# A change to a kernel

A Trainium2 kernel in Tile. Each change is traced through the code before it is run; then its result is given, and at the end why.

## The inputs

From the reference program:

~~~python
D_MODEL = 1024
BATCH = 1
SEQ = 128
DEPTH = 1
DEC_BATCH = 1
DEC_SEQ = 512
PAST_LEN = 256
GRID_W = 64
HEAD_DIM = 64
MIX_A = D_MODEL // 2
MIX_B = D_MODEL // 4
MIX_C = D_MODEL - MIX_A - MIX_B
N_HEADS_A = MIX_A // (2 * HEAD_DIM)
KEY_DIM_B = HEAD_DIM
VAL_DIM_B = HEAD_DIM
N_HEADS_B = MIX_B // VAL_DIM_B
N_HEADS_C = MIX_C // HEAD_DIM
N_KV_C = N_HEADS_C // 2
GQA_GROUP = N_HEADS_C // N_KV_C
D_FF = 4 * D_MODEL
Q_BLOCK = 128
CHUNK = 64
ROPE_THETA = 10000.0
ROPE_AXIS_PAIRS = HEAD_DIM // 4
ALPHA = (2 * DEPTH) ** 0.25
BETA = (8 * DEPTH) ** -0.25
LN_EPS = 1e-6
RMS_EPS = 1e-6
F_MIN = 1e-6
PROJ_SIZES = (MIX_A, MIX_A, MIX_A,
              N_HEADS_B * KEY_DIM_B, N_HEADS_B * KEY_DIM_B,
              N_HEADS_B * KEY_DIM_B,
              N_HEADS_B * VAL_DIM_B, N_HEADS_B * VAL_DIM_B,
              MIX_C, N_KV_C * HEAD_DIM, N_KV_C * HEAD_DIM)
N_IN = sum(PROJ_SIZES)
kernel_name = 'hybrid_diffusion_diffattn_hgrn2_gqa_step'
~~~

## The kernel

This version passes the check below. Parts that the changes do not touch are left out, as marked.

~~~python
import itertools
import math
from contextlib import ExitStack
import numpy as np
import concourse.bass as bass
import concourse.tile as tile
from concourse import mybir
from concourse._compat import with_exitstack
F32 = mybir.dt.float32
F32R = mybir.dt.float32r
U8 = mybir.dt.uint8
AF = mybir.ActivationFunctionType
ALU = mybir.AluOpType
AX = mybir.AxisListType
PSUM = bass.MemoryType.PSUM
P = 128
D = 1024
NK = D // P
NTOK = 640
NT = NTOK // P
NLAT = 512
NPAST = 256
NKEY = NLAT + NPAST
NKC = NKEY // P
HD = 64
NHA = 4
NHB = 4
DFF = 4 * D
NF = DFF // P
HALF = NTOK // 2
ALPHA = 2.0 ** 0.25
LAM_INIT = 0.8 - 0.6 * math.exp(0.0)
EPS = 1e-6
F_MIN = 1e-6
LN_FLOOR = 1e-19
X_FLOOR = -40.0
QSCALE = HD ** -0.5
CH = 64
NCH = NTOK // CH
LEVELS = (32, 16, 8)
GROUPS = ((0, 2), (2, 3))
GMAX = 3 * P
NWS = 5
NWR = 2
COL_QA, COL_KA, COL_VA = 0, 512, 1024
COL_QB, COL_FF, COL_FB, COL_IB = 1536, 1792, 2048, 2304
COL_C = 2816
def f32(ap):
    return ap.bitcast(F32)
@with_exitstack
def hybrid_layer_kernel(ctx: ExitStack, tc: tile.TileContext, T):
    nc = tc.nc
    V, A, G, PE = nc.vector, nc.scalar, nc.gpsimd, nc.tensor
    A.preload_act_table_set("natural_log_exp_and_others")
    const = ctx.enter_context(tc.tile_pool(name="const", bufs=1))
    wp = ctx.enter_context(tc.tile_pool(name="wp", bufs=NWS))
    def ctile(name, shape, dtype=F32):
        return const.tile(shape, dtype, tag=name, name=name)
    ident = ctile("ident", [P, P])
    sel = ctile("sel", [P, 2 * P])
    g1rows = ctile("g1rows", [P, 2 * P])
# ... lines 62 to 67 left out
    def split(hi, lo, src):
        A.copy(hi, src)
        V.tensor_tensor(lo, src, f32(hi), op=ALU.subtract)
    def wslots(name, src, cols, kper, row0=0, nslot=None, queue=None):
        n = sum(w for _, w in cols)
        nslot = nslot or NK // kper
        out = []
        for s in range(nslot):
            raw = wp.tile([P, kper * n], F32, tag="wr", name=f"{name}_r{s}", bufs=NWR)
            lo = wp.tile([P, kper * n], F32R, tag="wl", name=f"{name}_l{s}", bufs=NWS)
            hi = wp.tile([P, kper * n], F32R, tag="wh", name=f"{name}_h{s}", bufs=NWS)
            lv = lo.rearrange("p (k n) -> p k n", n=n)
            rv = raw.rearrange("p (k n) -> p k n", n=n)
            off = 0
            r0 = row0 + s * kper * P
            for c0, w in cols:
                (queue or nc.sync).dma_start(
                    rv[:, :, off : off + w],
                    src[r0 : r0 + kper * P, c0 : c0 + w].rearrange("(k p) n -> p k n", p=P),
                )
                off += w
            split(hi, lo, raw)
            hv = hi.rearrange("p (k n) -> p k n", n=n)
            for k in range(kper):
                out.append((hv[:, k, :], lv[:, k, :]))
        return out
    def mm3(ps, s, m, start, stop):
        PE.matmul(ps, s[0], m[0], start=start, stop=False)
        PE.matmul(ps, s[0], m[1], start=False, stop=False)
        PE.matmul(ps, s[1], m[0], start=False, stop=stop)
    def xcols(k, c0, n):
        return (xh[:, k, c0 : c0 + n], xl[:, k, c0 : c0 + n])
    cs = ctile("cs", [P, NK, P], F32R)
    def ada_rows(pool_ps, r, name, parts, bias=None):
        n = 2 * P
        if bias is not None:
            nc.gpsimd.dma_start(r[4:5, :], T["b_ada"][:, bias : bias + n])
        ps = pool_ps(name)
        for k in range(NK):
            PE.matmul(ps[:, :n], cs[:, k, :], parts[k][0], start=(k == 0), stop=False)
            PE.matmul(ps[:, :n], cs[:, k, :], parts[k][1], start=False, stop=(k == NK - 1))
        A.copy(r[0:4, :], ps[0:4, :n])
        return r
# ... lines 111 to 113 left out
    sc2 = ctile("sc2", [P, NK, 2])
    sh2 = ctile("sh2", [P, NK, 2])
# ... lines 116 to 118 left out
    mixed_pool = big.enter_context(tc.tile_pool(name="mixp", bufs=1))
    mixed = mixed_pool.tile([P, NK, NTOK], F32, tag="mixed", name="mixed")
# ... lines 121 to 125 left out
    NXT, NMISC = 2, 1
    pp = startps.enter_context(tc.tile_pool(name="startps", bufs=1, space=PSUM, reuse_waits="tile"))
    def fb_cols(*heads):
        return [(c + h * HD, HD) for h in heads for c in (COL_FF, COL_FB)]
    with ExitStack() as sctx:
        sp = sctx.enter_context(tc.tile_pool(name="startsb", bufs=1, reuse_waits="tile"))
        crow = sp.tile([32, P], F32, tag="crow", name="crow")
        rows = sp.tile([37, P], F32, tag="rows", name="rows")
# ... lines 134 to 139 left out
        zc = sp.tile([P, NK * P], F32, tag="zc", name="zc")
        G.memset(zc, 0.0)
        ps0 = pp.tile([P, 512], F32, tag="misc", name="ps_rows", bufs=NMISC)
        PE.transpose(ps0[:, 0:32], crow, ident[0:32, 0:32])
        b1c = sp.tile([P, 16], F32, tag="b1c", name="b1c")
        V.tensor_copy(b1c, ps0[:, 16:32])
        sil = sp.tile([P, 16], F32, tag="sil", name="sil")
        sg = sp.tile([P, 16], F32, tag="sg", name="sg")
# ... lines 148 to 155 left out
        def ada_load(j):
            parts = []
            for s in range(2):
                raw = sp.tile([P, 4, 2, P], F32, tag="adar0", name=f"adaw{j}_{s}", bufs=8)
                lo = sp.tile([P, 4, 2, P], F32R, tag="adal", name=f"adal{j}_{s}", bufs=4)
                hi = sp.tile([P, 4, 2, P], F32R, tag="adah", name=f"adah{j}_{s}", bufs=4)
# ... lines 162 to 168 left out
        def x_load(j):
            x_j = sp.tile([P, NT, P], F32, tag="x", name=f"x{j}", bufs=4)
            csl = slice(j * P, (j + 1) * P)
            nc.sync.dma_start(x_j[:, 0, :], T["x_prompt"][:, csl])
            nc.sync.dma_start(x_j[:, 1:NT, :], T["x_sample"][:, csl].rearrange("(t p) n -> p t n", p=P))
            return x_j
        ahead = 3
        LAG = 2
# ... lines 177 to 180 left out
        acc = [pp.tile([P, 512], F32, tag=f"acc{t}", name=f"acc{t}") for t in range(3)]
        w01 = []
        def first_gemm(j):
            for i in range(2):
                h, l = w01[j][0][:, i * P : (i + 1) * P], w01[j][1][:, i * P : (i + 1) * P]
                for st, mv, first, last in ((h, xh, True, False), (h, xl, False, False), (l, xh, False, True)):
                    PE.matmul(acc[i], st, mv[:, j, 0:512], start=first and j == 0, stop=last and j == NK - 1)
                    PE.matmul(acc[2][:, i * P : (i + 1) * P], st, mv[:, j, 512:NTOK],
                              start=first and j == 0 and i == 0, stop=last and j == NK - 1 and i == 1,
                              skip_group_check=True)
        for j in range(NK):
# ... lines 192 to 197 left out
            if j == 2:
# ... lines 199 to 204 left out
                mf = sp.tile([P, 4 * CH], F32, tag="mf", name="mf")
                nc.gpsimd.dma_start(mf, T["k_masks"])
                G.tensor_copy(masks.rearrange("p a b -> p (a b)"), mf)
            if j == 6:
                ps1 = pp.tile([P, 512], F32, tag="misc", name="ps_rows1", bufs=NMISC)
# ... lines 210 to 217 left out
            r = ada_rows(lambda nm: pp.tile([P, 512], F32, tag="ada", name=f"psada_{nm}", bufs=2),
                         sp.tile([4, 2 * P], F32, tag="adar", name=f"adar{j}", bufs=2),
                         f"s{j}", parts)
            px = pp.tile([P, 512], F32, tag="xt", name=f"psx{j}", bufs=NXT)
            for t in range(1, NT):
                PE.transpose(px[:, (t - 1) * P : t * P], x_j[:, t, :], ident)
            pm = pp.tile([P, 512], F32, tag="misc", name=f"psm{j}", bufs=NMISC)
# ... lines 225 to 229 left out
            xm = sp.tile([P, NTOK], F32, tag="xm", name=f"xm{j}", bufs=2)
# ... lines 231 to 237 left out
    p1 = big.enter_context(tc.tile_pool(name="p1", bufs=1, reuse_waits="tile"))
    def ps_mm(name):
        return pps.tile([P, 512], F32, tag="mm", name=name, bufs=2)
    def ps_o(name):
        return pps.tile([P, 512], F32, tag="o", name=name, bufs=2)
    def ps_s(name):
        return pps.tile([P, 1024], F32, tag="s", name=name, bufs=2)
    def p1t(tag, shape, dtype=F32, bufs=1, name=None):
        return p1.tile(shape, dtype, tag=tag, name=name or tag, bufs=bufs)
    def b_tile(h):
        return mixed[:, 5, :] if h == 2 else p1t(("b_b0", "b_b1", "", "u3")[h], [P, NTOK], name=f"b_b{h}")
# ... lines 249 to 256 left out
    pps = big.enter_context(tc.tile_pool(name="p1ps", bufs=2, space=PSUM, reuse_waits="tile"))
# ... lines 258 to 297 left out
    def fm_gemm(ps, wk, c0, a):
        sl = slice(a * HALF, (a + 1) * HALF)
        for k in range(NK):
            mm3(ps[:, 0:HALF], (wk[k][0][:, c0 : c0 + P], wk[k][1][:, c0 : c0 + P]), (xh[:, k, sl], xl[:, k, sl]),
                k == 0, k == NK - 1)
    def sigmoid_(t):
        A.activation(t, t, AF.Exp, scale=-1.0)
        A.activation(t, t, AF.Ln, bias=one)
        A.activation(t, t, AF.Exp, scale=-1.0)
    def gates(h):
        x = b = bb[h]
        k = mixed[:, 4, :] if h == 2 else p1t(("b_k0", "b_k1", "", "ao")[h], [P, NTOK], name=f"b_k{h}")
        sigmoid_(x)
        V.tensor_scalar(x, x, lbt[:, 4, h : h + 1], lbt[:, 3, h : h + 1], op0=ALU.mult, op1=ALU.add)
        V.tensor_scalar_max(x, x, F_MIN)
        V.tensor_scalar(k, x, -1.0, 1.0, op0=ALU.mult, op1=ALU.add)
        A.activation(x, x, AF.Ln)
        V.tensor_tensor_scan(b[0:HD], scanm[0:HD], x[0:HD], 0.0, op0=ALU.mult, op1=ALU.add)
        V.tensor_tensor_scan(b[HD:P, ::-1], scanm[HD:P], x[HD:P, ::-1], 0.0, op0=ALU.mult, op1=ALU.add)
        bk[h] = k
    def fm_half(name, wk, c0, a, evac):
        ps = ps_mm(f"ps{name}{a}")
        fm_gemm(ps, wk, c0, a)
        evac(slice(a * HALF, (a + 1) * HALF), ps[:, 0:HALF])
    def fb_gemm(h, wk, c0):
        bb[h] = b_tile(h)
        for a in range(2):
            fm_half(f"fb{h}", wk, c0, a, lambda sl, ps: V.tensor_scalar_max(bb[h][:, sl], ps, X_FLOOR))
    def q1_gemm(wk, c0):
        bq[1] = p1t("u5", [P, NTOK], name="b_q1")
        for a in range(2):
            fm_half("q1", wk, c0, a, lambda sl, ps: A.copy(bq[1][:, sl], ps))
    def q_silu(j):
        q = bq[j]
        t = p1t("a_vh", [P, NTOK], name=f"b_qs{j}")
        V.tensor_scalar_max(t, q, X_FLOOR)
        sigmoid_(t)
        V.tensor_tensor(q, q, t, op=ALU.mult)
    def tok_gemm(name, c0, dst, eng):
        wk = wslots(f"w{name}", T["w_in"], ((c0, 256),), 4)
        for t in range(NT):
            ps = ps_mm(f"ps{name}{t}")
            for k in range(NK):
                mm3(ps[:, 0:256], xcols(k, t * P, P), wk[k], k == 0, k == NK - 1)
            eng(dst[:, t, :], ps[:, 0:256])
    lq, lk = {}, {}
    for i, L in enumerate(LEVELS):
        lqk = p1t(("u0", "u1", "u2")[i], [P, 2, GMAX], name=f"b_lqk{L}")
        G.memset(lqk, 0.0)
        lq[L], lk[L] = lqk[:, 0, :], lqk[:, 1, :]
    def mrep(i, n):
        return masks[:, i : i + 1, :].to_broadcast([P, n, CH])
    F, R = slice(0, HD), slice(HD, P)
# ... lines 351 to 354 left out
    def b_scores(h):
# ... lines 356 to 360 left out
        A.copy(q[R], src)
        att = p1t(("a_kd1", "u7")[h % 2], [P, NT, CH], name=f"b_att{h}")
        qhat = p1t(("a_kl", "u8")[h % 2], [P, NTOK], name=f"b_qh{h}")
        dec = p1t("b_dec", [P, NCH], bufs=2, name=f"b_dec{h}")
# ... lines 365 to 374 left out
        for p0, npair in GROUPS:
# ... lines 376 to 380 left out
            qv, kv, bv = q[:, sl], k[:, sl], b[:, sl]
            kq = p1t(("a_vl", "u9")[h % 2], [P, 2, GMAX], name=f"b_kq{h}{p0}")
            kh, q8 = kq[:, 0, :], kq[:, 1, :]
            b3 = bv.rearrange("p (c t) -> p c t", t=CH)
# ... lines 385 to 390 left out
            for c in range(npair):
                PE.transpose(pt[:, c * P : (c + 1) * P], kh[:, c * P : (c + 1) * P], ident)
            kht = p1t("b_kht", [P, GMAX], bufs=2, name=f"b_kht{h}{p0}")
            A.copy(kht[:, 0:n], pt[:, 0:n])
            khts.append(kht)
            def blocks(dst, kt, qt, w, first, rows_=slice(0, P)):
                for i in range(n // w):
                    o = i * w % P
                    tc_ = slice(i * w, (i + 1) * w)
                    c0 = i * w // P * CH + i * w % CH
                    PE.matmul(dst[o : o + w, c0 : c0 + w], kt[rows_, tc_], qt[rows_, tc_],
                              start=first, stop=True, skip_group_check=True)
            def vw(ps):
                return ps[:, 0 : npair * CH].rearrange("p (c t) -> p c t", t=CH)
            ps1 = ps_s(f"pslv{h}{p0}")
            pl, p8, pd = ps1[:, 0:512], ps1[:, 512:768], ps1[:, 768:1024]
            for L in LEVELS:
                dt = p1t("tmp", [P, GMAX], bufs=3, name=f"b_d{h}{p0}{L}")
                d3 = dt[:, 0:n].rearrange("p (m l) -> p m l", l=2 * L)
                b3 = bv.rearrange("p (m l) -> p m l", l=2 * L)
                V.tensor_tensor(d3, b3, b3[:, :, L : L + 1].to_broadcast([P, n // (2 * L), 2 * L]), op=ALU.subtract)
                A.activation(dt[:, 0:n], dt[:, 0:n], AF.Abs)
                A.activation(dt[:, 0:n], dt[:, 0:n], AF.Exp, scale=-1.0)
                for r, src, dst, lo in ((F, k, lk[L], 0), (F, q, lq[L], L), (R, q, lq[L], 0), (R, k, lk[L], L)):
                    V.tensor_tensor(
                        dst[r, 0:n].rearrange("p (m l) -> p m l", l=2 * L)[:, :, lo : lo + L],
                        src[r, sl].rearrange("p (m l) -> p m l", l=2 * L)[:, :, lo : lo + L],
                        d3[r, :, lo : lo + L], op=ALU.mult)
                if L == 8:
                    blocks(p8, lk[L], lq[L], CH, True)
                else:
                    blocks(pl, lk[L], lq[L], 2 * L, L == 32)
            A.copy(av, vw(pl))
            V.copy_predicated(av, mrep(0, npair), vw(p8))
            d8 = p1t("tmp", [P, GMAX], bufs=3, name=f"b_d8{h}{p0}")
            k8 = p1t("tmp", [P, GMAX], bufs=3, name=f"b_k8{h}{p0}")
            d3 = d8[:, 0:n].rearrange("p (m l) -> p m l", l=8)
            b3 = bv.rearrange("p (m l) -> p m l", l=8)
# ... lines 429 to 440 left out
        return hc, att, qhat, dec, st, stn, khts
    def b_state(h, parts):
        hc, att, qhat, dec, st, stn, khts = parts
        pu = ps_s(f"psu{h}").rearrange("p (e c) -> p e c", e=2)
        for (p0, npair), kht in zip(GROUPS, khts):
            for c in range(npair):
                for e in range(2):
                    r = slice(e * CH, (e + 1) * CH)
                    PE.matmul(pu[:, e, (p0 + c) * HD : (p0 + c + 1) * HD], kht[r, c * P : (c + 1) * P],
                              ib[r, p0 + c, hc], start=True, stop=True)
        def u(r, c):
            return pu[r, c % 2, c // 2 * HD : (c // 2 + 1) * HD]
        def step(r, dst, c):
            V.scalar_tensor_tensor(dst, st[r, c, :], dec[r, c : c + 1], u(r, c), op0=ALU.mult, op1=ALU.add)
        A.copy(st[F, 1, :], u(F, 0))
        A.copy(st[R, 0, :], u(R, 1))
        for c in range(2, NCH - 1):
            step(F, st[F, c + 1, :], c)
            step(R, st[R, NCH - c, :], NCH + 1 - c)
        step(F, stn[F], 1)
        step(R, stn[R], 0)
        nc.gpsimd.dma_start(T["new_state_fwd"][h], stn[F, :])
        nc.gpsimd.dma_start(T["new_state_bwd"][h], stn[R, :])
    def b_out(h, parts):
        hc, att, qhat, dec, st, stn, khts = parts
        po = ps_s(f"psob{h}").rearrange("p (e c) -> p e c", e=2)
        for c in range(NCH):
            e, pr = c % 2, c // 2
            r = slice(e * CH, (e + 1) * CH)
            d = po[r, e, pr * HD : (pr + 1) * HD]
            PE.matmul(d, att[r, pr, :], ib[r, pr, hc], start=True, stop=False)
            PE.matmul(d, qhat[:, c * CH : (c + 1) * CH], st[:, c, :], start=False, stop=True)
        for e in range(2):
            r = slice(e * CH, (e + 1) * CH)
            A.copy(ob[r, :, hc], po[r, e, 0 : NT * HD].rearrange("p (t v) -> p t v", v=HD))
    def b_final():
        n = NT * 256
        o4 = ob.rearrange("p t (h v) -> p (t h) v", v=HD)
        o1 = ob.rearrange("p t v -> p (t v)")
        g1 = gb.rearrange("p t v -> p (t v)")
        sq = mixed[:, 0:2, :].rearrange("p a b -> p (a b)")
        ss = p1t("b_ss", [P, NT * NHB])
        A.activation(sq, o1, AF.Square)
        V.tensor_reduce(ss, sq.rearrange("p (g v) -> p g v", v=HD), axis=AX.X, op=ALU.add)
        A.activation(ss, ss, AF.Ln, scale=1.0 / HD, bias=eps)
        A.activation(ss, ss, AF.Exp, scale=-0.5)
        V.tensor_tensor(o4, o4, ss.rearrange("p (g o) -> p g o", o=1).to_broadcast([P, NT * NHB, HD]), op=ALU.mult)
        V.tensor_tensor(o4, o4, gng.rearrange("p (o v) -> p o v", o=1).to_broadcast([P, NT * NHB, HD]), op=ALU.mult)
        V.tensor_scalar_max(sq, g1, X_FLOOR)
        sigmoid_(sq)
        V.tensor_tensor(sq, sq, g1, op=ALU.mult)
        V.tensor_tensor(o1, o1, sq, op=ALU.mult)
        for i in range(2):
            pt = ps_s(f"psbt{i}")
            for t in range(NT):
                PE.transpose(pt[:, t * P : (t + 1) * P], ob[:, t, i * P : (i + 1) * P], ident)
            A.copy(mixed[:, blk[4 + i], :], pt[:, 0:NTOK])
    def rope(dst, src, tmp, t, nh):
        def br(tab):
            return tab[:, t : t + 1, :].to_broadcast([P, nh, HD])
        V.tensor_tensor(dst.rearrange("p (h d) -> p h d", d=HD), src.rearrange("p (h d) -> p h d", d=HD),
                        br(rope_c), op=ALU.mult)
        V.tensor_tensor(tmp.rearrange("p (h i two) -> p h i two", h=nh, two=2),
                        src.rearrange("p (h i two) -> p h i two", h=nh, two=2)[:, :, :, ::-1],
                        rope_s[:, t : t + 1, :].rearrange("p o (i two) -> p o i two", two=2).to_broadcast([P, nh, 32, 2]),
                        op=ALU.mult)
        V.tensor_tensor(dst, dst, tmp, op=ALU.add)
    class Grp:
        pass
    def new_grp(name, par, ck, cv):
        g = Grp()
        g.name = name
        g.par = par
        g.src = (ck, cv)
        g.z = []
        return g
    def cache(g):
        kv = p1t(("u11", "b_xs")[g.par], [P, 2, 2, P], name=f"ckv{g.name}")
        g.ck, g.cv = kv[:, 0], kv[:, 1]
        for dst, src in zip((g.ck, g.cv), g.src):
            nc.gpsimd.dma_start(dst, src.rearrange("(c p) n -> p c n", p=P))
    def z_tile(g, t):
        if t == 0:
            return p1t("a_zc", [P, 512], bufs=2, name=f"z{g.name}0")
        if g.par:
            return p1t(f"u{6 + t}", [P, 512], name=f"z{g.name}{t}")
        return p1t("a_z", [P, 512], bufs=4, name=f"z{g.name}{t}")
    def vals(g, c, c0, n):
        if c < 4:
            return g.z[1 + c][:, g.vcol + c0 : g.vcol + c0 + n]
        return g.cv[:, c - 4, c0 : c0 + n]
    def keys(g):
        tags = (("a_kd0", "a_kd1", "a_kl"), ("a_vh", "a_vl", "u3"))[g.par]
        g.kd = [p1t(tags[m], [P, NKEY], F32R, name=f"kd{m}{g.name}") for m in range(2)]
        g.kl = p1t(tags[2], [P, NKEY], F32R, name=f"kl{g.name}")
        for lo, n, srcs in ((0, NLAT, [z[:, g.kcol : g.kcol + P] for z in g.z[1:]]),
                            (NLAT, NPAST, [g.ck[:, 0, :], g.ck[:, 1, :]])):
            pk = ps_o(f"psk{g.name}{lo}")
            for i, s in enumerate(srcs):
                PE.transpose(pk[:, i * P : (i + 1) * P], s, ident)
            for m in range(2):
                r = slice(m * HD, (m + 1) * HD)
                for r2 in (slice(0, HD), slice(HD, P)):
                    A.copy(g.kd[m][r2, lo : lo + n], pk[r, 0:n])
                V.tensor_tensor(g.kl[r, lo : lo + n], pk[r, 0:n], f32(g.kd[m][r, lo : lo + n]), op=ALU.subtract)
    def queries(g, pairs):
        g.q = {}
        for j, (col, ms) in enumerate(pairs):
            pq = ps_o(f"psq{g.name}{j}")
            for i in range(4):
                PE.transpose(pq[:, i * P : (i + 1) * P], g.z[1 + i][:, col : col + P], ident)
            for hf, (tag, m) in enumerate(ms):
                qt = p1t(("a_q0", "a_q1", "b_k0", "b_k1")[tag], [P, NLAT], F32R, name=f"q{g.name}{tag}")
                src = pq[hf * HD : (hf + 1) * HD, :]
                rh = slice(m * HD, (m + 1) * HD)
                rl = slice((1 - m) * HD, (2 - m) * HD)
                A.mul(qt[rh], src, QSCALE)
                V.scalar_tensor_tensor(qt[rl], src, QSCALE, f32(qt[rh]), op0=ALU.mult, op1=ALU.subtract)
                g.q[tag] = (qt, m)
    def ctx_qk(g, qcols, kcol):
        g.cqk = p1t("tmp", [P, 3, P], bufs=3, name=f"cqk{g.name}")
        pc = ps_o(f"psc{g.name}")
        n = len(qcols)
        for i, c in enumerate(list(qcols) + [kcol]):
            PE.transpose(pc[:, i * P : (i + 1) * P], g.z[0][:, c : c + P], ident)
        A.mul(g.cqk[:, 0:n, :].rearrange("p a b -> p (a b)"), pc[:, 0 : n * P], QSCALE)
        A.copy(g.cqk[:, 2, :], pc[:, n * P : (n + 1) * P])
    def softmax_map(g, tag, t, sm, col, name):
        qt, m = g.q[tag]
        ps = ps_s(f"pss{name}")
        qs = slice((t - 1) * P, t * P)
        r = slice(m * HD, (m + 1) * HD)
        for lo, n in ((0, 512), (512, 256)):
            PE.matmul(ps[:, lo : lo + n], qt[:, qs], g.kd[m][:, lo : lo + n], start=True, stop=False)
            PE.matmul(ps[:, lo : lo + n], qt[r, qs], g.kl[r, lo : lo + n], start=False, stop=True)
        nm = p1t("a_nm", [P, 1], bufs=4, name=f"nm{name}")
        V.tensor_reduce(nm, ps[:, 0:NKEY], axis=AX.X, op=ALU.max, negate=True)
        pr = p1t(f"u{next(p_count) % 3}", [P, NKEY], name=f"p{name}")
        A.activation(pr, ps[:, 0:NKEY], AF.Exp, bias=nm, accum_out=sm[:, col : col + 1])
        return pr
    def transpose_p(pr, name):
        pT = p1t(f"u{4 + next(pt_count) % 3}", [P, NKC, P], name=f"pT{name}")
        for s in range(2):
            pt = ps_o(f"pst{name}{s}")
            for c in range(3):
                PE.transpose(pt[:, c * P : (c + 1) * P], pr[:, (3 * s + c) * P : (3 * s + c + 1) * P], ident)
            dst = pT[:, 3 * s : 3 * s + 3, :].rearrange("p c t -> p (c t)")
            if s:
                V.tensor_copy(dst, pt[:, 0:384])
            else:
                A.copy(dst, pt[:, 0:384])
        return pT
    def av(po, g, pT, c0, n):
        for c in range(NKC):
            PE.matmul(po, pT[:, c, :], vals(g, c, c0, n), start=(c == 0), stop=(c == NKC - 1))
    pt_count = itertools.count()
    p_count = itertools.count()
    def a_gemm(h):
        g = new_grp(f"A{h}", h % 2, T["cache_a_k"][:, h * P : (h + 1) * P], T["cache_a_v"][:, h * P : (h + 1) * P])
        g.kcol = P
        wk = wslots(f"wa{h}", T["w_in"], [(c + h * P, P) for c in (COL_QA, COL_KA, COL_VA)], 2)
        for t in range(NT):
            ps = ps_mm(f"psA{h}{t}")
            for k in range(NK):
                mm3(ps[:, 0:384], xcols(k, t * P, P), wk[k], k == 0, k == NK - 1)
            if t == 0:
                z = z_tile(g, t)
                A.copy(z[:, 0:384], ps[:, 0:384])
                nc.gpsimd.dma_start(T["new_a_k"][:, h * P : (h + 1) * P], z[:, P : 2 * P])
                nc.gpsimd.dma_start(T["new_a_v"][:, h * P : (h + 1) * P], z[:, 2 * P : 3 * P])
            else:
                z = z_tile(g, t)
                rope(z[:, 0:256], ps[:, 0:256], z[:, 256:512], t - 1, 4)
                A.copy(z[:, 256:384], ps[:, 256:384])
            g.z.append(z)
        g.vcol = 256
        return g
    def a_out(g, po, t):
        V.tensor_copy(g.o[:, t, :], po)
        sq = p1t("b_b1", [P, 256], name=f"sq{g.name}{t}")
        A.activation(sq[:, 0:P], po, AF.Square, accum_out=g.ss[:, t : t + 1])
    def a_norm(g, h):
        A.activation(g.ss, g.ss, AF.Ln, scale=1.0 / P, bias=epsA)
        A.activation(g.ss, g.ss, AF.Exp, scale=-0.5)
        for lo, hi in ((0, 1), (1, NT)):
            po = ps_o(f"psao{h}{lo}")
            for t in range(lo, hi):
                V.tensor_scalar(g.o[:, t, :], g.o[:, t, :], g.ss[:, t : t + 1], None, op0=ALU.mult)
                PE.transpose(po[:, (t - lo) * P : (t - lo + 1) * P], g.o[:, t, :], ident)
            A.mul(mixed[:, blk[h], lo * P : hi * P], po[:, 0 : (hi - lo) * P], subc)
    def a_ctx(g, h):
        ps = ps_s(f"pscs{h}").rearrange("p (m k) -> p m k", m=2)
        for m in range(2):
            r = slice(m * HD, (m + 1) * HD)
            PE.matmul(ps[:, m, 0:P], g.cqk[r, 0, :], g.cqk[r, 2, :], start=True, stop=True)
        nm = p1t("a_cnm", [P, 2], bufs=2, name=f"cnm{h}")
        sm = p1t("a_csm", [P, 2], bufs=2, name=f"csm{h}")
        V.tensor_reduce(nm, ps[:, :, 0:P], axis=AX.X, op=ALU.max, negate=True)
        pr = p1t("b_b0", [P, 512], name=f"cp{h}")
        for m in range(2):
            A.activation(pr[:, m * P : (m + 1) * P], ps[:, m, 0:P], AF.Exp, bias=nm[:, m : m + 1],
                         accum_out=sm[:, m : m + 1])
        V.reciprocal(sm, sm)
        V.tensor_tensor(sm, sm, cvec, op=ALU.mult)
        V.tensor_scalar(pr[:, P : 2 * P], pr[:, P : 2 * P], sm[:, 1:2], None, op0=ALU.mult)
        V.scalar_tensor_tensor(pr[:, 0:P], pr[:, 0:P], sm[:, 0:1], pr[:, P : 2 * P], op0=ALU.mult, op1=ALU.add)
        pt = ps_o(f"psct{h}")
        PE.transpose(pt[:, 0:P], pr[:, 0:P], ident)
        A.copy(pr[:, 2 * P : 3 * P], pt[:, 0:P])
        po = ps_o(f"psco{h}")
        PE.matmul(po[:, 0:P], pr[:, 2 * P : 3 * P], g.z[0][:, 2 * P : 3 * P], start=True, stop=True)
        a_out(g, po[:, 0:P], 0)
    def a_attn(g, h):
        queries(g, [(0, ((2 * (h % 2), 0), (2 * (h % 2) + 1, 1)))])
        keys(g)
        g.o = p1t("ao", [P, NT, P], name=f"ao{h}")
        g.ss = p1t("ass", [P, NT], bufs=2, name=f"ass{h}")
        ctx_qk(g, (0,), P)
        a_ctx(g, h)
        pipeline([a_unit(g, h, t) for t in range(1, NT)])
        a_norm(g, h)
    def a_unit(g, h, t):
        nm = f"A{h}{t}"
        def s1():
            sm = p1t("a_sm", [P, 2], bufs=3, name=f"sm{nm}")
            pr = [softmax_map(g, 2 * (h % 2) + m, t, sm, m, f"{nm}{m}") for m in range(2)]
            V.reciprocal(sm, sm)
            V.tensor_tensor(sm, sm, cvec, op=ALU.mult)
            A.mul(pr[1], pr[1], sm[:, 1:2])
            V.scalar_tensor_tensor(pr[0], pr[0], sm[:, 0:1], pr[1], op0=ALU.mult, op1=ALU.add)
            return pr[0]
        def s3(pT):
            po = ps_o(f"psav{nm}")
            av(po[:, 0:P], g, pT, 0, P)
            a_out(g, po[:, 0:P], t)
        return s1, s3, nm
    def pipeline(units):
        prs, pts = {}, {}
        for n in range(len(units) + 2):
            if n < len(units):
                prs[n] = units[n][0]()
            m = n - 1
            if 0 <= m < len(units):
                pts[m] = transpose_p(prs.pop(m), units[m][2])
            m = n - 2
            if 0 <= m < len(units):
                units[m][1](pts.pop(m))
    def c_gemm():
        g = new_grp("C", 0, T["cache_c_k"], T["cache_c_v"])
        g.kcol = 256
        wk = wslots("wc", T["w_in"], ((COL_C, 512),), 2)
        for t in range(NT):
            ps = ps_mm(f"psC{t}")
            for k in range(NK):
                mm3(ps, xcols(k, t * P, P), wk[k], k == 0, k == NK - 1)
            sq = p1t("tmp", [P, GMAX], bufs=3, name=f"csq{t}")
            ss = p1t("c_ss", [P, 6], bufs=2, name=f"css{t}")
            A.activation(sq, ps[:, 0:384], AF.Square)
            V.tensor_reduce(ss, sq.rearrange("p (g v) -> p g v", v=HD), axis=AX.X, op=ALU.add)
            A.activation(ss, ss, AF.Ln, scale=1.0 / HD, bias=eps)
            A.activation(ss, ss, AF.Exp, scale=-0.5)
            if t == 0:
                z = z_tile(g, t)
                zn = z[:, 0:384]
            else:
                z = z_tile(g, t)
                zt = p1t("tmp", [P, GMAX], bufs=3, name=f"zn{t}")
                zn = zt[:, 0:384]
            V.tensor_tensor(zn.rearrange("p (g v) -> p g v", v=HD), ps[:, 0:384].rearrange("p (g v) -> p g v", v=HD),
                            ss.rearrange("p (g o) -> p g o", o=1).to_broadcast([P, 6, HD]), op=ALU.mult)
            for lo, n, gg in ((0, 4, qng), (256, 2, kng)):
                zz = zn[:, lo : lo + n * HD].rearrange("p (g v) -> p g v", v=HD)
                V.tensor_tensor(zz, zz, gg.rearrange("p (o v) -> p o v", o=1).to_broadcast([P, n, HD]), op=ALU.mult)
            if t == 0:
                A.copy(z[:, 384:512], ps[:, 384:512])
                nc.gpsimd.dma_start(T["new_c_k"], z[:, 256:384])
                nc.gpsimd.dma_start(T["new_c_v"], z[:, 384:512])
            else:
                rt = p1t("tmp", [P, GMAX], bufs=3, name=f"rt{t}")
                rope(z[:, 0:384], zn, rt, t - 1, 6)
                A.copy(z[:, 384:512], ps[:, 384:512])
            g.z.append(z)
        g.vcol = 384
        return g
    def c_ctx(g):
        ps = ps_s("psccs").rearrange("p (n k) -> p n k", n=2)
        for j in range(4):
            n = j // 2
            r = slice(n * HD, (n + 1) * HD)
            PE.matmul(ps[:, n, (j % 2) * P : (j % 2 + 1) * P], g.cqs[j][r, :], g.cqk[r, 2, :], start=True, stop=True)
        nm = p1t("c_cnm", [P, 4])
        sm = p1t("c_csm", [P, 4])
        V.tensor_reduce(nm.rearrange("p (n m) -> p n m", n=2), ps[:, :, 0:256].rearrange("p n (m k) -> p n m k", m=2), axis=AX.X, op=ALU.max, negate=True)
        pr = p1t("b_b0", [P, 512], name="cpC")
        for j in range(4):
            A.activation(pr[:, j * P : (j + 1) * P], ps[:, j // 2, (j % 2) * P : (j % 2 + 1) * P], AF.Exp, bias=nm[:, j : j + 1],
                         accum_out=sm[:, j : j + 1])
        pt = ps_o("pscct")
        for j in range(4):
            PE.transpose(pt[:, j * P : (j + 1) * P], pr[:, j * P : (j + 1) * P], ident)
        A.copy(pr, pt)
        po = ps_o("pscco")
        for j in range(4):
            v0 = g.vcol + (j // 2) * HD
            PE.matmul(po[:, j * HD : (j + 1) * HD], pr[:, j * P : (j + 1) * P], g.z[0][:, v0 : v0 + HD],
                      start=True, stop=True)
        c_out(g, po, sm, 0)
    def c_out(g, po, sm, t):
        V.reciprocal(sm, sm)
        o = p1t("tmp", [P, 256], bufs=3, name=f"c_o{t}")
        V.tensor_tensor(o.rearrange("p (m v) -> p m v", v=HD), po[:, 0:256].rearrange("p (m v) -> p m v", v=HD),
                        sm.rearrange("p (m o) -> p m o", o=1).to_broadcast([P, 4, HD]), op=ALU.mult)
        pt = ps_mm(f"psot{t}")
        for i in range(2):
            PE.transpose(pt[:, i * P : (i + 1) * P], o[:, i * P : (i + 1) * P], ident)
        A.copy(mixed[:, 6:8, t * P : (t + 1) * P], pt[:, 0:256].rearrange("p (i n) -> p i n", i=2))
    def c_ctx_qk(g):
        g.cqk = p1t("tmp", [P, 3, P], bufs=3, name="cqkC")
        cq = p1t("tmp", [P, 3, P], bufs=3, name="cqC")
        pc = ps_o("pscC")
        for i, c in enumerate((0, P, 256)):
            PE.transpose(pc[:, i * P : (i + 1) * P], g.z[0][:, c : c + P], ident)
        A.copy(g.cqk[:, 2, :], pc[:, 256:384])
        A.mul(g.cqk[0:HD, 0, :], pc[0:HD, 0:P], QSCALE)
        A.mul(g.cqk[0:HD, 1, :], pc[HD:P, 0:P], QSCALE)
        A.mul(cq[HD:P, 0, :], pc[0:HD, P : 2 * P], QSCALE)
        A.mul(cq[HD:P, 1, :], pc[HD:P, P : 2 * P], QSCALE)
        g.cqs = [g.cqk[:, 0, :], g.cqk[:, 1, :], cq[:, 0, :], cq[:, 1, :]]
    def c_attn(g):
        queries(g, [(0, ((0, 0), (1, 0))), (P, ((2, 1), (3, 1)))])
        keys(g)
        c_ctx_qk(g)
        c_ctx(g)
        g.sm, g.po = {}, {}
        pipeline([c_unit(g, t, j) for t in range(1, NT) for j in range(4)])
    def c_unit(g, t, j):
        nm = f"C{t}{j}"
        def s1():
            if j == 0:
                g.sm[t] = p1t("c_sm", [P, 4], bufs=3, name=f"sm{nm}")
            return softmax_map(g, j, t, g.sm[t], j, nm)
        def s3(pT):
            if j == 0:
                g.po[t] = ps_mm(f"psavC{t}")
            av(g.po[t][:, j * HD : (j + 1) * HD], g, pT, (j // 2) * HD, HD)
            if j == 3:
                c_out(g, g.po[t], g.sm[t], t)
        return s1, s3, nm
    def ada_cols(c0, dst, k0, bias):
        wk = wslots(f"wad{c0}", T["w_ada"], ((c0, 256),), 4)
        r = const.tile([4, 2 * P], F32, tag="adar", name=f"adar{c0}")
        pm = ps_mm(f"psada{c0}")
        ada_rows(lambda nm: pm, r, f"c{c0}", wk)
        pm = pm[:, 256:260]
        for i in range(2):
            PE.matmul(pm[:, 2 * i : 2 * i + 2], r[:, i * P : (i + 1) * P], selc, start=True, stop=True)
        for i in range(2):
            V.tensor_scalar(dst[:, k0 + i, :], pm[:, 2 * i : 2 * i + 2], colc[:, bias + k0 + i : bias + k0 + i + 1], None, op0=ALU.add)
    def ada_r(c0, getps, r):
        wk = wslots(f"wad{c0}", T["w_ada"], ((c0, 256),), 4)
        return ada_rows(lambda nm: getps(f"psada{nm}"), r, f"c{c0}", wk, c0)
    def ada_bcast(r, p0, dst, off, getps, name):
        pm = getps(f"psab{name}{off}")
        for v in range(2):
            PE.matmul(pm[:, v * 256 : (v + 1) * 256], sel[p0 : p0 + 5, v * P : (v + 1) * P], r, start=True, stop=True)
        for v in range(2):
            A.copy(dst[v][:, off : off + 256], pm[:, v * 256 : (v + 1) * 256])
    gates(0)
    q_silu(0)
    parts = {0: b_scores(0)}
    wk = wslots("wfb1", T["w_in"], fb_cols(1) + [(COL_QB + P, P)], 4)
    fb_gemm(1, wk, 0)
# ... lines 813 to 817 left out
    fb_gemm(3, wk, P)
    b_state(0, parts[0])
    parts[1] = b_scores(1)
    q_silu(1)
    gates(2)
    b_out(0, parts[0])
    tok_gemm("gb", COL_IB + 256, gb, A.copy)
    b_state(1, parts[1])
    parts[2] = b_scores(2)
    gates(3)
    b_out(1, parts[1])
    ga = [a_gemm(0)]
    cache(ga[0])
    b_state(2, parts[2])
    parts[3] = b_scores(3)
    b_out(2, parts[2])
    b_state(3, parts[3])
    for i in range(4):
        ada_cols(3 * D + i * 256, sh2, 2 * i, 21)
    a_attn(ga[0], 0)
    b_out(3, parts[3])
    b_final()
    for h in range(1, NHA):
        ga.append(a_gemm(h))
        cache(ga[h])
        a_attn(ga[h], h)
        if h == 1:
            for i in range(4):
                ada_cols(4 * D + i * 256, sc2, 2 * i, 29)
    gc = c_gemm()
    cache(gc)
    for i in range(4):
        ada_r(2 * D + i * 256, ps_mm, g1rows[32 * i : 32 * i + 5, :])
    c_attn(gc)
    a2 = ctile("a2", [P, NK, 2])
    b2 = ctile("b2", [P, NK, 2])
    for v in range(2):
        V.tensor_tensor(a2[:, :, v], sc2[:, :, v], colc[:, 0:8], op=ALU.mult)
        V.tensor_tensor(b2[:, :, v], sc2[:, :, v], colc[:, 8:16], op=ALU.mult)
    V.tensor_tensor(b2, b2, sh2, op=ALU.add)
    for lo, n in ((0, 384), (384, 256)):
        for k in range(NK):
            split(xh[:, k, lo : lo + n], xl[:, k, lo : lo + n], mixed[:, blk[k], lo : lo + n])
    big.close()
    xnp = ctx.enter_context(tc.tile_pool(name="xnp", bufs=1, reuse_waits="tile"))
    xn = xnp.tile([P, NT, D], F32, tag="xn", name="xn")
    for t in range(NT):
        nc.gpsimd.dma_start(xn[:, t, :], T["x_prompt"] if t == 0 else T["x_sample"][(t - 1) * P : t * P, :])
    hp = ctx.enter_context(tc.tile_pool(name="hidp", bufs=NF, reuse_waits="tile"))
    fps = ctx.enter_context(tc.tile_pool(name="ffps", bufs=8, space=PSUM, reuse_waits="tile"))
    def ps_f(name):
        return fps.tile([P, 512], F32, tag="f", name=name)
    def htile(name):
        return hp.tile([P, NTOK], F32, tag="hid", name=name)
    rowp = ctx.enter_context(tc.tile_pool(name="rowp", bufs=1, reuse_waits="tile"))
    def gate_rows(r, name, n):
        out = [rowp.tile([P, 512], F32, tag=f"row{v}", name=f"{name}{n}{v}") for v in range(2)]
        for i in range(2):
            p0 = 32 * (2 * n + i)
            ada_bcast(r[p0 : p0 + 5, :], p0, out, i * 256, ps_f, f"{name}{n}")
        return out
    def small(tag, shape, name, bufs=2):
        return rowp.tile(shape, F32, tag=tag, name=name, bufs=bufs)
    def residual(t, n, ps, grow, alpha):
        sl = slice(n * 512, (n + 1) * 512)
        g = grow[1 if t == 0 else 0]
        tmp = small("t2k", [P, 512], f"rt{alpha}{t}{n}", 3)
        V.tensor_tensor(tmp, ps, g, op=ALU.mult)
        if alpha is None:
            V.tensor_tensor(xn[:, t, sl], xn[:, t, sl], tmp, op=ALU.add)
        else:
            V.scalar_tensor_tensor(xn[:, t, sl], xn[:, t, sl], alpha, tmp, op0=ALU.mult, op1=ALU.add)
    stats = {}
    def half_stats(t, n, tagn):
        if n == 0:
            stats[t] = rowp.tile([P, 2, 6], F32, tag=f"bs{t}", name=f"bs{tagn}{t}")
        V.bn_stats(stats[t][:, n, :], xn[:, t, n * 512 : (n + 1) * 512])
    def mean_rstd(t, tagn):
        mv = small("mv", [P, 3], f"mv{tagn}{t}")
        V.bn_aggr(mv[:, 0:2], stats[t])
        A.activation(mv[:, 1:2], mv[:, 1:2], AF.Ln, bias=eps)
        A.activation(mv[:, 1:2], mv[:, 1:2], AF.Exp, scale=-0.5)
        V.tensor_scalar(mv[:, 2:3], mv[:, 0:1], -1.0, None, op0=ALU.mult)
        return mv[:, 2:3], mv[:, 1:2]
    def normalize(t):
        nmu, rstd = mean_rstd(t, "a")
        V.tensor_tensor(nmu, nmu, rstd, op=ALU.mult)
        A.activation(xn[:, t, :], xn[:, t, :], AF.Identity, scale=rstd, bias=nmu)
    def to_h2(t):
        v = 1 if t == 0 else 0
        for q in range(2):
            pt = ps_f(f"psh{t}{q}")
# ... lines 910 to 913 left out
            for k in range(4):
                kk = q * 4 + k
                A.activation(h2[:, k, :], pt[:, k * P : (k + 1) * P], AF.Identity,
                             scale=a2[:, kk, v : v + 1], bias=b2[:, kk, v : v + 1])
            ksl = slice(q * 4, (q + 1) * 4)
            split(xh[:, ksl, t * P : (t + 1) * P], xl[:, ksl, t * P : (t + 1) * P], h2)
    torder = (1, 2, 0, 3, 4)
    torder = (0, 1, 2, 3, 4)
    for n in range(2):
        g1r = gate_rows(g1rows, "g1", n)
        wk = wslots(f"wo{n}", T["w_out"], ((n * 512, 512),), 2)
        for t in torder:
# ... lines 926 to 934 left out
    def row_halves(nm):
        out = []
        for q in range(2):
            r = htile(f"{nm}{q}")[:, 0:512]
            nc.gpsimd.dma_start(r, T[nm][:, q * 512 : (q + 1) * 512].to_broadcast([P, 512]))
            out.append(r)
        return out
    l1 = [row_halves("ln1_g"), row_halves("ln1_b")]
# ... lines 943 to 946 left out
    def ff1_unit(i, a, wk, j):
        ps = ps_f(f"psf{i}{a}")
        for k in range(NK):
            h, l = wk[k][0][:, j * P : (j + 1) * P], wk[k][1][:, j * P : (j + 1) * P]
            sl = slice(a * HALF, (a + 1) * HALF)
            PE.matmul(ps[:, 0:HALF], h, xh[:, k, sl], start=(k == 0), stop=False)
            PE.matmul(ps[:, 0:HALF], h, xl[:, k, sl], start=False, stop=False)
            PE.matmul(ps[:, 0:HALF], l, xh[:, k, sl], start=False, stop=(k == NK - 1))
        hs = hid[i][:, a * HALF : (a + 1) * HALF]
        A.activation(hs, ps[:, 0:HALF], AF.Relu)
        V.tensor_tensor(hs, hs, ps[:, 0:HALF], op=ALU.mult)
    for c in range(NF // 2):
        wk = wslots(f"wf{c}", T["w_ff1"], ((c * 256, 256),), 4)
        for j in range(2):
            hid.append(htile(f"hid{2 * c + j}"))
        if c == 0:
            for a in range(2):
                for j in range(2):
                    ff1_unit(2 * c + j, a, wk, j)
                if a == 0:
                    to_h2(NT - 1)
        else:
            for j in range(2):
                for a in range(2):
                    ff1_unit(2 * c + j, a, wk, j)
        if 2 <= c < 2 + NT:
            t = c - 2
            for q in range(2):
# ... lines 975 to 977 left out
        if 9 <= c < 13:
            i = c - 9
            ada_r(5 * D + i * 256, ps_f, g1rows[32 * i : 32 * i + 5, :])
    for n in range(2):
        acc = [ps_f(f"psy{n}{t}") for t in range(NT)]
        last = NF - 8
        wall = []
        for s in range(NF // 2):
            wk = wslots(f"wg{n}_{s}", T["w_ff2"], ((n * 512, 512),), 2, row0=s * 256, nslot=1)
            for j in range(2):
                i = 2 * s + j
                hh, hl = xh[:, i % 8, :], xl[:, i % 8, :]
                split(hh, hl, hid[i])
                wall.append(wk[j])
                if i < last:
                    for t in range(NT):
                        ts_ = slice(t * P, (t + 1) * P)
                        mm3(acc[t], (hh[:, ts_], hl[:, ts_]), wk[j], i == 0, False)
        g2r = gate_rows(g1rows, "g2", n)
        if n == 1:
            l2 = [row_halves("ln2_g"), row_halves("ln2_b")]
        for t in range(NT):
            ts_ = slice(t * P, (t + 1) * P)
            for i in range(last, NF):
                mm3(acc[t], (xh[:, i % 8, ts_], xl[:, i % 8, ts_]), wall[i], False, i == NF - 1)
            residual(t, n, acc[t], g2r, None)
            half_stats(t, n, "b")
            if n == 1:
                nmu, rstd = mean_rstd(t, "b")
                for q in range(2):
                    sl = slice(q * 512, (q + 1) * 512)
                    V.scalar_tensor_tensor(xn[:, t, sl], xn[:, t, sl], nmu, l2[0][q], op0=ALU.add, op1=ALU.mult)
                    V.scalar_tensor_tensor(xn[:, t, sl], xn[:, t, sl], rstd, l2[1][q], op0=ALU.mult, op1=ALU.add)
                    dst = T["y_prompt"] if t == 0 else T["y_sample"][(t - 1) * P : t * P, :]
                    nc.sync.dma_start(dst[:, sl], xn[:, t, sl])
_SHAPES = {
    "x_prompt": (128, 1024), "x_sample": (512, 1024),
# ... lines 1015 to 1022 left out
_OUTS = [
# ... lines 1024 to 1028 left out
def _constants():
    f = np.float32
    grid = 64
    row = np.repeat(np.arange(NLAT // grid, dtype=f), grid)
    col = (np.arange(NLAT) % grid).astype(f)
    inv = (f(10000.0) ** (-np.arange(16, dtype=f) / f(16))).astype(f)
    ang = np.concatenate([row[:, None] * inv, col[:, None] * inv], axis=-1).astype(f)
    c, s = np.cos(ang).astype(f), np.sin(ang).astype(f)
    cd = np.repeat(c, 2, axis=1)
    sd = np.stack([-s, s], axis=-1).reshape(NLAT, HD)
    def lay(a):
        return np.ascontiguousarray(a.reshape(4, P, HD).transpose(1, 0, 2).reshape(P, 4 * HD))
# ... lines 1041 to 1043 left out
    masks = np.tile(np.stack(m, axis=1).astype(f).reshape(CH, 4 * CH), (2, 1))
# ... lines 1045 to 1051 left out
def kernel(**inputs):
# ... lines 1053 to 1056 left out
    def add(name, a):
        a = np.ascontiguousarray(a)
        arrays[f"in_{name}"] = a
        aps[name] = nc.dram_tensor(f"in_{name}", a.shape, mybir.dt.from_np(a.dtype), kind="ExternalInput").ap()
# ... lines 1061 to 1067 left out
    for name, shape, _ in _OUTS:
        aps[name] = nc.dram_tensor(f"out_{name}", shape, F32, kind="ExternalOutput").ap()
# ... lines 1070 to 1074 left out
~~~

## The check

Each version is built for the chip and then run in the instruction-level simulator with its race detector on. The run must end, and the outputs must be finite and agree with the reference within bounds. A version can fail by a data race, a semaphore race, a deadlock, NaN or inf, wrong values, a read of memory that it has not written, or a refusal by the build. The simulator fills memory that was never written with NaN and refuses most reads of bytes that still belong to an earlier tile. Tile gives a tile its slot at its first write; tiles of one tag take their slots in the order in which the code first writes them, while other ready work may be reordered; a deadlock over slots is found when the kernel is built. The race detector takes semaphore waits and drains, with what follows from them, as order. Queue order serves between TensorE's matmuls and transposes, except in the row-tile case below; on another engine it does not order a compute instruction's write after an earlier compute instruction's read, whatever the distance. It also counts as data races, when nothing orders them, two engines on one PSUM bank and 32-partition quadrant, reads included; two matmuls from different row tiles of one tiling mode into one bank and quadrant; and two Pool instructions in which different Q7 cores both read or both write the same 16 partitions, the cores being counted from each operand's start partition. A wait on an engine's compute instruction covers its earlier compute instructions. Most reads of SBUF or PSUM bytes last written under another tensor's name are refused, padding included.

## Change 1, to the kernel above

~~~diff
--- before.py
+++ after.py
@@ -511,6 +511,7 @@
         g = Grp()
         g.name = name
         g.par = par
+        g.qtags = ("a_q0", "a_q1", "b_b1", "u6") if name == "C" else ("a_q0", "a_q1", "b_k0", "b_k1")
         g.src = (ck, cv)
         g.z = []
         return g
@@ -550,7 +551,7 @@
             for i in range(4):
                 PE.transpose(pq[:, i * P : (i + 1) * P], g.z[1 + i][:, col : col + P], ident)
             for hf, (tag, m) in enumerate(ms):
-                qt = p1t(("a_q0", "a_q1", "b_k0", "b_k1")[tag], [P, NLAT], F32R, name=f"q{g.name}{tag}")
+                qt = p1t(g.qtags[tag], [P, NLAT], F32R, name=f"q{g.name}{tag}")
                 src = pq[hf * HD : (hf + 1) * HD, :]
                 rh = slice(m * HD, (m + 1) * HD)
                 rl = slice((1 - m) * HD, (2 - m) * HD)
@@ -579,7 +580,7 @@
         A.activation(pr, ps[:, 0:NKEY], AF.Exp, bias=nm, accum_out=sm[:, col : col + 1])
         return pr
     def transpose_p(pr, name):
-        pT = p1t(f"u{4 + next(pt_count) % 3}", [P, NKC, P], name=f"pT{name}")
+        pT = p1t(f"u{4 + next(pt_count) % 2}", [P, NKC, P], name=f"pT{name}")
         for s in range(2):
             pt = ps_o(f"pst{name}{s}")
             for c in range(3):
@@ -598,8 +599,9 @@
     def a_gemm(h):
         g = new_grp(f"A{h}", h % 2, T["cache_a_k"][:, h * P : (h + 1) * P], T["cache_a_v"][:, h * P : (h + 1) * P])
         g.kcol = P
+        g.vcol = 256
         wk = wslots(f"wa{h}", T["w_in"], [(c + h * P, P) for c in (COL_QA, COL_KA, COL_VA)], 2)
-        for t in range(NT):
+        def tile_(t):
             ps = ps_mm(f"psA{h}{t}")
             for k in range(NK):
                 mm3(ps[:, 0:384], xcols(k, t * P, P), wk[k], k == 0, k == NK - 1)
@@ -613,11 +615,11 @@
                 rope(z[:, 0:256], ps[:, 0:256], z[:, 256:512], t - 1, 4)
                 A.copy(z[:, 256:384], ps[:, 256:384])
             g.z.append(z)
-        g.vcol = 256
+        g.tiles = [lambda t=t: tile_(t) for t in range(NT)]
         return g
     def a_out(g, po, t):
         V.tensor_copy(g.o[:, t, :], po)
-        sq = p1t("b_b1", [P, 256], name=f"sq{g.name}{t}")
+        sq = p1t("b_kht", [P, GMAX], bufs=2, name=f"sq{g.name}{t}")
         A.activation(sq[:, 0:P], po, AF.Square, accum_out=g.ss[:, t : t + 1])
     def a_norm(g, h):
         A.activation(g.ss, g.ss, AF.Ln, scale=1.0 / P, bias=epsA)
@@ -650,15 +652,13 @@
         po = ps_o(f"psco{h}")
         PE.matmul(po[:, 0:P], pr[:, 2 * P : 3 * P], g.z[0][:, 2 * P : 3 * P], start=True, stop=True)
         a_out(g, po[:, 0:P], 0)
-    def a_attn(g, h):
+    def a_prep(g, h):
         queries(g, [(0, ((2 * (h % 2), 0), (2 * (h % 2) + 1, 1)))])
         keys(g)
         g.o = p1t("ao", [P, NT, P], name=f"ao{h}")
         g.ss = p1t("ass", [P, NT], bufs=2, name=f"ass{h}")
         ctx_qk(g, (0,), P)
         a_ctx(g, h)
-        pipeline([a_unit(g, h, t) for t in range(1, NT)])
-        a_norm(g, h)
     def a_unit(g, h, t):
         nm = f"A{h}{t}"
         def s1():
@@ -673,10 +673,14 @@
             po = ps_o(f"psav{nm}")
             av(po[:, 0:P], g, pT, 0, P)
             a_out(g, po[:, 0:P], t)
+            if t == NT - 1:
+                a_norm(g, h)
         return s1, s3, nm
-    def pipeline(units):
+    def pipeline(units, pre, post):
         prs, pts = {}, {}
         for n in range(len(units) + 2):
+            for f in pre.get(n, ()):
+                f()
             if n < len(units):
                 prs[n] = units[n][0]()
             m = n - 1
@@ -685,11 +689,14 @@
             m = n - 2
             if 0 <= m < len(units):
                 units[m][1](pts.pop(m))
+            for f in post.get(n, ()):
+                f()
     def c_gemm():
         g = new_grp("C", 0, T["cache_c_k"], T["cache_c_v"])
         g.kcol = 256
+        g.vcol = 384
         wk = wslots("wc", T["w_in"], ((COL_C, 512),), 2)
-        for t in range(NT):
+        def tile_(t):
             ps = ps_mm(f"psC{t}")
             for k in range(NK):
                 mm3(ps, xcols(k, t * P, P), wk[k], k == 0, k == NK - 1)
@@ -720,7 +727,7 @@
                 rope(z[:, 0:384], zn, rt, t - 1, 6)
                 A.copy(z[:, 384:512], ps[:, 384:512])
             g.z.append(z)
-        g.vcol = 384
+        g.tiles = [lambda t=t: tile_(t) for t in range(NT)]
         return g
     def c_ctx(g):
         ps = ps_s("psccs").rearrange("p (n k) -> p n k", n=2)
@@ -766,13 +773,12 @@
         A.mul(cq[HD:P, 0, :], pc[0:HD, P : 2 * P], QSCALE)
         A.mul(cq[HD:P, 1, :], pc[HD:P, P : 2 * P], QSCALE)
         g.cqs = [g.cqk[:, 0, :], g.cqk[:, 1, :], cq[:, 0, :], cq[:, 1, :]]
-    def c_attn(g):
+    def c_prep(g):
         queries(g, [(0, ((0, 0), (1, 0))), (P, ((2, 1), (3, 1)))])
         keys(g)
         c_ctx_qk(g)
         c_ctx(g)
         g.sm, g.po = {}, {}
-        pipeline([c_unit(g, t, j) for t in range(1, NT) for j in range(4)])
     def c_unit(g, t, j):
         nm = f"C{t}{j}"
         def s1():
@@ -827,28 +833,50 @@
     gates(3)
     b_out(1, parts[1])
     ga = [a_gemm(0)]
-    cache(ga[0])
+    for f in ga[0].tiles:
+        f()
     b_state(2, parts[2])
     parts[3] = b_scores(3)
     b_out(2, parts[2])
     b_state(3, parts[3])
+    gr = {0: ga[0]}
+    def start(h):
+        gr[h] = a_gemm(h) if h < NHA else c_gemm()
+    def tiles(h, *ts):
+        for t in ts:
+            gr[h].tiles[t]()
+    def prep(h):
+        cache(gr[h])
+        if h < NHA:
+            a_prep(gr[h], h)
+        else:
+            c_prep(gr[h])
+    def gate_cols(c0, dst, bias, *js):
+        for i in js:
+            ada_cols(c0 * D + i * 256, dst, 2 * i, bias)
+    gate_cols(3, sh2, 21, 0, 1, 2, 3)
+    prep(0)
+    late_b = [lambda: b_out(3, parts[3]), b_final]
+    nu = NT - 1
+    units = [None] * (NHA * nu + 4 * nu)
+    pre, post = {}, {}
+    for h in range(NHA):
+        for t in range(1, NT):
+            n = h * nu + t - 1
+            pre.setdefault(n, []).append(lambda n=n, h=h, t=t: units.__setitem__(n, a_unit(gr[h], h, t)))
+        n = h * nu
+        post[n] = [lambda h=h: start(h + 1), lambda h=h: tiles(h + 1, 0, 1)]
+        post[n + 1] = [lambda h=h: tiles(h + 1, 2, 3)]
+        post[n + 2] = [lambda h=h: tiles(h + 1, 4), lambda h=h: prep(h + 1)]
+        post[n + 3] = [lambda h=h: gate_cols(4, sc2, 29, h)]
+    post[0] = late_b + post[0]
+    for t in range(1, NT):
+        for j in range(4):
+            n = NHA * nu + (t - 1) * 4 + j
+            pre.setdefault(n, []).append(lambda n=n, t=t, j=j: units.__setitem__(n, c_unit(gr[NHA], t, j)))
     for i in range(4):
-        ada_cols(3 * D + i * 256, sh2, 2 * i, 21)
-    a_attn(ga[0], 0)
-    b_out(3, parts[3])
-    b_final()
-    for h in range(1, NHA):
-        ga.append(a_gemm(h))
-        cache(ga[h])
-        a_attn(ga[h], h)
-        if h == 1:
-            for i in range(4):
-                ada_cols(4 * D + i * 256, sc2, 2 * i, 29)
-    gc = c_gemm()
-    cache(gc)
-    for i in range(4):
-        ada_r(2 * D + i * 256, ps_mm, g1rows[32 * i : 32 * i + 5, :])
-    c_attn(gc)
+        post[NHA * nu + 2 * i] = [lambda i=i: ada_r(2 * D + i * 256, ps_mm, g1rows[32 * i : 32 * i + 5, :])]
+    pipeline(units, pre, post)
     a2 = ctile("a2", [P, NK, 2])
     b2 = ctile("b2", [P, NK, 2])
     for v in range(2):
~~~

### Trace

Step 1. Hunks in order.
- new_grp: adds `g.qtags`; C takes tags a_q0, a_q1, b_b1, u6.
- queries: takes its tag from `g.qtags`.
- transpose_p: pT alternates over u4, u5 rather than u4, u5, u6.
- a_gemm: vcol set early; the tile loop becomes the closures `g.tiles`.
- a_out: sq moves from tag b_b1 to b_kht (bufs=2).
- a_attn becomes a_prep; a_norm moves into s3 of the unit with `t == NT - 1`.
- pipeline: gains `pre` and `post` hooks.
- c_gemm and c_attn: the same split into tiles and c_prep.
- Driver: one pipeline of 32 units; the next head's gemm, cache and prep are interleaved; late_b, gate_cols and ada_r are placed in hooks.

Step 2. Index walk. `nu = 4`, `units` has 16 + 16 = 32 entries. A unit (h,t) is 4h+t-1 and C unit (t,j) is 16+4(t-1)+j. Unit n is set in pre[n]. Its s1 runs at n, its transpose at n+1 and its s3 at n+2.
First trip: n=0 creates A0 t=1, runs s1, then post[0] runs b_out(3), b_final, start(1), tiles(1,0,1). Middle: post[8] starts A3, post[9] makes tiles 2 and 3, post[10] makes tile 4 and prep(3), and pre[12] needs gr[3], which exists. Last: n=33 runs s3 of unit 31 and c_out for t=4.
start(4) runs at post[12] and prep(4) at post[14], before unit 16. Keys 16, 18, 20, 22 do not collide with 0..15. The lambdas bind n, h, t, j, i by default, and every `gr[h]` is filled before it is read.

Step 3. Do the z tiles of head h+2 overwrite head h? Parity 0 uses a_z (bufs=4); parity 1 uses u7..u10. At post[4h+4], tile t=1 of head h+2 wants the slot of head h's z[1]. That tile is still read by `vals` in s3 of unit 4h+3, at n=4h+5, later in the code. The rope write must wait, and psA{h+2}1 holds one of two mm banks meanwhile.
What runs before the release is s1 of unit 4h+5, the transposes of 4h+4, and s3 plus a_norm of head h. None takes an mm tile or a later weight slot, so the wait ends. For C, at post[12], zn and rt may hold two of three tmp slots; n=13 needs no tmp.
a_zc (bufs=2): z0 of head h was last read in a_ctx(h) and by its output DMAs, so it comes free.

Step 4. Tag ao has bufs=1. prep(h+1) at post[4h+2] reaches a_ctx, whose a_out does `V.tensor_copy(g.o[:, t, :], po)`. Head h's ao is still written by s3 at 4h+3, 4h+4, 4h+5 and read by a_norm at 4h+5. Is this a cycle?
The blocked copy holds psco, one of two "o" banks. Later o tiles before the release, in code order for h=0: pst of unit 2 (two), psav of unit 1, pst of unit 3, psav of unit 2, pst of unit 4, psav of unit 3, psao twice. Slots come from a free pool, so one remaining bank serves them in turn if each is evacuated without ao(h+1).
The pst tiles drain into pT. The psav tiles drain into ao(h) and sq. The psao tiles drain into mixed. pst of unit 4 belongs to head 1, but its pr needs only q, kd, kl of head 1, none built from g.o.
So a_norm(h) completes, ao is released, and the copy runs. The base code already has a first write that waits on readers later in the code: pr[1] of A unit k+1 has count 2k+3, the tag of pr[0] of unit k, transposed afterwards.

Step 5. Are ss, sq and the other statistics safe in that window? ass has bufs=2; ss(h+1) wants the slot of h-1, released by a_norm(h-1) at n=4h+1. sq is written and finished by one Square, so both b_kht slots recycle; the khts of b_scores(3) are last read in b_state(3), before prep(0). c_sm has bufs=3 and at most two live.

Step 6. Does pT on two tags suffice? At iteration n, pT(n-1) is written while pT(n-2) is live; its tag was last pT(n-3), consumed by s3 at iteration n-1. No wait depends on itself.

Step 7. Keys, queries and caches of overlapping heads. A0 uses a_q0/a_q1, a_kd0/a_kd1/a_kl, u11; A1 uses b_k0/b_k1, a_vh/a_vl/u3, b_xs. These are disjoint. A2's queries at post[6] reuse A0's, whose last s1 was n=3; its cache reuses u11, last read at n=5.
C overlaps A3, which holds b_k0 and b_k1, and C takes b_b1 and u6. With sq off b_b1 and pT off u6, no live tile remains on either among the printed users. [P,512] at 4 bytes fits b_b1's [P,640], and u6 asks for less than pT did.

Step 8. late_b now follows prep(0) and unit 0. b_out(3) reads att (u7), qhat (u8), st and ib. Unit 0 uses u0 and u1, and A1's first u7 and u8 writes follow in the code. b_final uses mixed[:, 0:2] as scratch; every a_norm now comes after it (the first at n=5), so no head result is erased whatever blk holds. The tags inside b_scores are partly left out; no verdict is drawn from them.

Step 9. Weight slots. wa holds 4 of 5 pairs from post[4h] until tile 4 at post[4h+2]. gate_cols at 4h+3 wants 2: one is free and others follow. wc holds 4 from post[12] to post[14]; ada_r starts at 16. gate_cols(4,…,h) covers sc2 columns 0..7 once for h=0..3, before a2 reads them.

Step 10. C's mm banks. po[t] is held from n=18 to 21, and psada at 18 and 20 and psot at 21 use the other bank, each evacuated independently. ada_r reads cs, weights and a row of b_ada only. Within po[t] the j groups remain sequential, so a `start=True`, which the Trainium skill says clears the bank's bits, interrupts no open group.

Step 11. PSUM hazards. Tiles keep their own banks: s 4, o 2, mm 2, total 8. No tile gains a second concurrent engine, and no new operand form appears. The matmuls in pscs with K rows 0–63 and 64–127 land in separate banks (`m=2` over 1024 columns). prep(0) calls cache before keys, so ck and cv are written before being read.

Step 12. Weighing. No certain fault was found. The riskiest access is the early write of ao(h+1); it is closed by `if t == NT - 1: a_norm(g, h)` depending on nothing that the blocked copy produces, with one o bank left to circulate. The remaining doubt is a slot deadlock at build. The forecast is that the version should pass.

Verdict before the run: it passes the check (chance of passing: 77 in 100).

### Result

The version deadlocked.

~~~text
DeadlockException: Deadlock detected!
Tile ckvA2_3409 (needed by I-3410, InstDMACopy from kernel.py::522) is waiting for a slot of tag 'u11' of pool 'p1' (bufs=1); all of that tag's slots are held by ckvA0_2537.
Tile ckvA3_3883 (needed by I-3884, InstDMACopy from kernel.py::522) is waiting for a slot of tag 'b_xs' of pool 'p1' (bufs=1); all of that tag's slots are held by ckvA1_2935.
Tile wad4352_h1_3527 (needed by I-3529, InstTensorCopy from kernel.py::69) is waiting for a slot of tag 'wh' of pool 'wp' (bufs=5); all of that tag's slots are held by wa2_h0_3126, wa2_h1_3134, wa2_h2_3142, wa2_h3_3150, wad4352_h0_3521.
Tile wa3_r1_3606 (needed by I-3609, InstDMACopy from kernel.py::84) is waiting for a slot of tag 'wr' of pool 'wp' (bufs=2); all of that tag's slots are held by wa3_r0_3598, wad4352_r1_3525.
Tile ao1_2972 (needed by I-2998, InstTensorCopy from kernel.py::621) is waiting for a slot of tag 'ao' of pool 'p1' (bufs=1); all of that tag's slots are held by ao0_2574.
Tile zA21_3210 (needed by I-3211, InstTensorTensor from kernel.py::501) is waiting for a slot of tag 'a_z' of pool 'p1' (bufs=4); all of that tag's slots are held by zA01_2037, zA02_2067, zA03_2097, zA04_2127.
Tile pstA040_3104 (needed by I-3105, InstMatmult from kernel.py::587) is waiting for a slot of tag 'o' of pool 'p1ps' (bufs=2); all of that tag's slots are held by psavA02_3035, psco1_2996.
Tile pA111_3097 (needed by I-3098, InstActivation from kernel.py::580) is waiting for a slot of tag 'u0' of pool 'p1' (bufs=1); all of that tag's slots are held by pA040_3009.
Tile psA23_3305 (needed by I-3306, InstMatmult from kernel.py::95) is waiting for a slot of tag 'mm' of pool 'p1ps' (bufs=2); all of that tag's slots are held by psA21_3185, psA22_3275.
Tile pssA130_3336 (needed by I-3337, InstMatmult from kernel.py::575) is waiting for a slot of tag 's' of pool 'p1ps' (bufs=2); all of that tag's slots are held by pssA111_3090, pssA121_3225.
[cut]
~~~

## Trying a fix

The message has ao1_2972 waiting on ao0_2574, and pstA040_3104 on psavA02_3035 and psco1_2996. The new `post[n + 2]` hook runs `prep(1)` before A0's last three s3. Its `V.tensor_copy(g.o[:, t, :], po)` waits for ao0, freed by a_norm(0) at n=5. The A10 Square reads the same bank of psco1 on another engine, so it follows that copy. sqA10 precedes sqA02 in tag b_kht, and first writes keep code order, so sqA02's Square waits too, holding psavA02. Both o banks stand; a_norm(0) never comes. The z, u0, mm, s and weight waits fit as consequences; the list is cut. The repair needs separate storage for overlapping heads' ao. b_b1 has the same 640 floats; C, overlapping A3, must then take ao, which A2 frees at n=13.

~~~diff
--- before.py
+++ after.py
@@ -512,5 +512,5 @@
         g.name = name
         g.par = par
-        g.qtags = ("a_q0", "a_q1", "b_b1", "u6") if name == "C" else ("a_q0", "a_q1", "b_k0", "b_k1")
+        g.qtags = ("a_q0", "a_q1", "ao", "u6") if name == "C" else ("a_q0", "a_q1", "b_k0", "b_k1")
         g.src = (ck, cv)
         g.z = []
@@ -656,5 +656,5 @@
         queries(g, [(0, ((2 * (h % 2), 0), (2 * (h % 2) + 1, 1)))])
         keys(g)
-        g.o = p1t("ao", [P, NT, P], name=f"ao{h}")
+        g.o = p1t(("ao", "b_b1")[g.par], [P, NT, P], name=f"ao{h}")
         g.ss = p1t("ass", [P, NT], bufs=2, name=f"ass{h}")
         ctx_qk(g, (0,), P)
~~~

The copy of head h+1 no longer waits for head h, so its Square, the b_kht order and psco move on. ao2 starts at post[6] after a_norm(0) at n=5, ao3 at post[10] after n=9, and C at post[14] after n=13. No tag grows: both hold [P, 640]. A left-out holder of b_b1, or a second slot cycle hidden by the first, remains possible; a pass is the likelier outcome. Chance of passing: 82 in 100.

The patched version passed the check.

The pass confirms that separate storage for adjacent heads' `ao` ends the deadlock and that no second slot cycle lay behind it; the patched version was not run on a chip. The Square link was not tested alone: the printed part of the message names no wait on `b_kht`, and the link is read from the code. The patch cures the fault for the check, adds no tag and keeps the interleaving. C's third query now needs A2's `ao` released first, which `post[14]` follows. The forecast allowed for left-out holders of `b_b1`.

## Why change 1 failed

The rule that decides the case is the check's: tiles of one tag are first written in the order in which the code writes them. A free `b_kht` slot therefore does not help a later sq while the earlier one is unwritten. Before the change `a_attn` ended with `a_norm(g, h)`, ahead of the next head's gemm, so no first write of a later `ao` stood before the current head's Squares.

On a chip. The build stops while the instructions are being ordered, so no program exists and nothing reaches a chip.

The trace in hindsight. Step 4 found the right wait but dismissed it: "one remaining bank serves them in turn if each is evacuated without ao(h+1)". The condition was never tested for `sq`. Step 5 then asserted "sq is written and finished by one Square, so both b_kht slots recycle", looking at slot count and lifetime but not at first-write order. Step 4's claim that "a_norm(h) completes" therefore fails, and step 12 rests on it. The conclusions in steps 3 and 9 that the wait for `a_z` ends and that further weight slots follow failed with it; the message lists both waits. The printed `a_out` and the place of `prep(1)` in `post[2]` were enough to see this. Step 4's list of later `o` tiles was in the right order, and the patched version needed only other tags for `ao` and for one query of C.

To carry over. When software pipelining moves the next unit's first write of a single-slot tile ahead of the current unit's last use, trace every later tile of the tags that follow the blocked write, scratch included: first-write order can stall work that does not need the blocked data.
